# A change to a kernel

A Trainium2 kernel in Tile. Each change is traced through the code before it is run; then its result is given, and at the end why.

## The inputs

From the reference program:

~~~python
D_MODEL = 1024
BATCH = 1
SEQ = 256
DEPTH = 2
N_MIXERS = 2
N_ATTN_LAYERS = (DEPTH + 1) // 2
N_HGRN_LAYERS = DEPTH // 2
ATT_HEADS = 16
ATT_HEAD_DIM = 64
ATT_KV_HEADS = 2
Q_LORA_RANK = 256
IDX_HEADS = 8
IDX_DIM = 128
INDEX_TOPK = 256
Q_BLOCK = 128
ATT_KV_DIM = ATT_KV_HEADS * ATT_HEAD_DIM
ATT_IN_DIM = Q_LORA_RANK + 2 * ATT_KV_DIM + IDX_DIM + IDX_HEADS
HGRN_EXPAND = 128
HGRN_HEADS = D_MODEL // HGRN_EXPAND
HGRN_F_DIM = HGRN_HEADS * HGRN_EXPAND
HGRN_V_DIM = D_MODEL // HGRN_HEADS
HGRN_CHUNK = 64
HGRN_IN_DIM = 2 * HGRN_F_DIM + D_MODEL + D_MODEL
D_FF = -(-8 * D_MODEL // (3 * 256)) * 256
ROPE_THETA = 500000.0
ATT_ROT_DIM = ATT_HEAD_DIM // 4
IDX_ROT_DIM = IDX_DIM // 4
DEEPNORM_ALPHA = (2 * DEPTH) ** 0.25
DEEPNORM_BETA = (8 * DEPTH) ** -0.25
LN_EPS = 1e-5
RMS_EPS = 1e-6
DEPTH_2 = 1
CHUNK = 64
GLA_HEADS = 4
GLA_DK = 128
GLA_DV = 256
GLA_LOWRANK = 16
GLA_GATE_TEMP = 16.0
MLA_HEADS = 8
MLA_Q_LORA = 384
MLA_KV_LORA = 256
MLA_NOPE = 128
def setup_inputs(seed=0):
    out = dict(first_inputs(seed))
    for name, value in second_inputs(seed + 1).items():
        if name != "x":
            out[name + "_2"] = value
    return out
def setup_inputs(seed=0):
    import zlib
    import numpy as np
    out = dict(_drawn_inputs(seed))
    spreads = {}
    factors = {'att_g_cq': 7.5,
     'att_g_ik': 7.673,
     'att_b_ik': 8.0,
     'hgrn_g_norm': 7.647,
     'gla_norm_2': 27.536,
     'q_norm_2': 8.0,
     'kv_norm_2': 8.0,
     'b_gate_2': 8.0,
     'post_mix_norm_2': 3.307,
     'pre_ffn_norm_2': 3.423,
     'post_ffn_norm_2': 17.106,
     'b_a2_2': 3.976}
    for name, (base, spread) in spreads.items():
        noise = np.random.default_rng([zlib.crc32(name.encode()), seed]).standard_normal(out[name].shape)
        drawn = base * np.exp(spread * noise) if base else spread * noise
        out[name] = __import__('jax').numpy.asarray(drawn.astype(out[name].dtype))
    for name, factor in factors.items():
        out[name] = (out[name] * factor).astype(out[name].dtype)
    return out
~~~

## The kernel

This version passes the check below. Parts that the changes do not touch are left out, as marked.

~~~python
import contextlib
import math
import numpy as np
import concourse.bass as bass
from concourse import mybir
F32 = mybir.dt.float32
F32R = mybir.dt.float32r
BF16 = mybir.dt.bfloat16
I32 = mybir.dt.int32
U32 = mybir.dt.uint32
AF = mybir.ActivationFunctionType
ALU = mybir.AluOpType
AX = mybir.AxisListType
P = 128
D = 1024
DFF = 2816
ALPHA = 4.0 ** 0.25
LN_EPS = 1e-5
RMS_EPS = 1e-6
# ... lines 20 to 37 left out
def _consts():
# ... lines 39 to 47 left out
    for l in range(7):
# ... lines 49 to 51 left out
        lev.append(np.where(late, (r >= mid) & (r <= t), (r > t) & (r < mid)))
        if l:
            msk.append(((r % 64 // (2 * h) == t // (2 * h)) & ((r % (2 * h)) < h))[:, :64][:, late[0, :64]])
    lev.append(r <= t)
# ... lines 56 to 65 left out
    off, cols = {}, 0
    for k, v in c.items():
        off[k] = (cols, v.shape[1])
        cols += v.shape[1]
    return np.ascontiguousarray(np.concatenate(list(c.values()), 1).astype(np.float32)), off
CONSTS, OFF = _consts()
class Net:
    def __init__(self, tc, ins, consts, out, ctx):
        self.tc, self.nc, self.ins, self.consts, self.out = tc, tc.nc, ins, consts, out
        pool = lambda name, bufs, **kw: ctx.enter_context(tc.tile_pool(name=name, bufs=bufs, **kw))
        self.cp = pool("cp", 1)
        self.sb = {k: pool(k, n) for k, n in BUFS.items()}
        ps = bass.MemoryType.PSUM
# ... lines 79 to 91 stand in the diff
                    i, last[i.engine].name,
                    mybir.DependencyInfo(mybir.DependencyClass.NoSync, mybir.DependencyReason.DATA), reason="later",
                )
    def tile(self, tag, shape, dt, name):
        return self.sb[tag].tile(list(shape), dt, tag=tag, name=name)
    def w4(self, shape=(P, D), dt=F32, name="w4"):
        return self.tile("w4", shape, dt, name)
    def g4(self, shape=(P, D), dt=F32, name="g4"):
        return self.tile("g4", shape, dt, name)
    def w2(self, s, shape=(P, 512), dt=F32, name="w2"):
        return self.tile("w2a" if s == 0 else "w2b", shape, dt, name)
    def w1(self, s, shape=(P, 256), dt=F32, name="w1"):
        return self.tile("w1a" if s == 0 else "w1b", shape, dt, name)
    def sm(self, s, n=8, dt=F32, name="sm"):
        return self.tile("sma" if s == 0 else "smb", (P, n), dt, name)
    def xt(self, name="xt"):
        return self.tile("xt", (P, 8, P), F32R, name)
    def bank(self, tag, shape=(P, 512), name=None):
        tag = BANKS.get(tag, tag)
        return self.ps[tag].tile(list(shape), F32, tag=tag, name=name or tag)
    def const(self, key, rows=P):
        o, n = OFF[key]
        return self.consts[0:rows, o : o + n]
    def load(self, tile, src, queue=None):
# ... lines 116 to 124 left out
    def row(self, src, tile, queue=None):
        n = src.shape[0]
        return self.load(tile[:, :n], src[None, :].to_broadcast([P, n]), queue)
    def halves(self, hi, lo, src, eng=None):
        self.nc.scalar.activation(hi, src, AF.Copy)
        if eng is None:
            self.nc.vector.tensor_sub(lo, src, hi.bitcast(F32))
            return
        for i in range(0, src.shape[-1], PIECE):
            c = slice(i, min(i + PIECE, src.shape[-1]))
            eng.tensor_sub(lo[:, c], src[:, c], hi[:, c].bitcast(F32))
    def unit(self, view, src, n, key=None):
        raw = self.tile("raw", (P, 1024), F32, "raw")
        hi = self.tile("rhi", (P, 1024), F32R, "rhi")
        lo = self.tile("rlo", (P, 1024), F32R, "rlo")
        self.nc.sync.dma_start(view(raw), src)
        self.halves(hi[:, :n], lo[:, :n], raw[:, :n], self.nc.gpsimd if key in ON_POOL else None)
        return hi, lo
    def group(self, w, c0, cn, K, key=None, k=0):
        KT = K // P
        step = max(1, 1024 // cn)
        res = []
        for k0 in range(k, KT, step):
            kt = min(step, KT - k0)
            hi, lo = self.unit(
                lambda raw: raw[:, : kt * cn].rearrange("p (k n) -> p k n", k=kt),
                w[k0 * P : (k0 + kt) * P, c0 : c0 + cn].rearrange("(k p) n -> p k n", p=P),
                kt * cn, key,
            )
# ... lines 154 to 159 stand in the diff
        mm(out, xh, wl, start=False, stop=False)
        mm(out, xl, wh, start=False, stop=stop)
    def proj(self, out, X, grp, sl=slice(None)):
        n = len(grp)
        for i, (k, wh, wl) in enumerate(grp):
            self.mm3(out, X[0][:, k, :], X[1][:, k, :], wh[:, sl], wl[:, sl], i == 0, i == n - 1)
    def copy(self, out, in_, site):
        if site in ON_ACT:
            self.nc.scalar.activation(out, in_, AF.Copy)
        else:
            self.nc.vector.tensor_copy(out, in_)
    def scaled(self, out, in_, scale, site):
        if site in ON_ACT:
            self.nc.scalar.activation(out, in_, AF.Copy, scale=scale)
        else:
            self.nc.vector.tensor_scalar(out, in_, scale, None, ALU.mult)
    def blocksT(self, blocks, tag="t"):
        tp = self.bank(tag, (P, 4, P))
        for j, b in enumerate(blocks):
            self.nc.tensor.transpose(tp[:, j, :], b, self.ident)
        return tp[:, : len(blocks), :]
    def cols(self, src, a, n):
        return [src[:, (a + j) * P : (a + j + 1) * P] for j in range(n)]
    def splitT(self, src, hi, lo, nb, tag="t"):
        for a in range(0, nb, 4):
            m = min(4, nb - a)
            self.halves(hi[:, a : a + m, :], lo[:, a : a + m, :], self.blocksT(self.cols(src, a, m), tag))
    def newT(self, src, tag="t"):
# ... lines 188 to 193 stand in the diff
        return r
    def rstd(self, s, src, n, eps):
        self.nc.vector.tensor_scalar(src, src, eps, None, ALU.add)
        return self.root(s, src, n)
    def meanvar(self, s, views):
        st = self.sm(s, 12, name="st")
        for i, v in enumerate(views):
            self.nc.vector.bn_stats(st[:, 6 * i : 6 * i + 6], v)
        mv = self.sm(s, 2, name="mv")
        self.nc.vector.bn_aggr(mv, st[:, : 6 * len(views)])
        return mv
    def meansq(self, src, dst, junk, n):
        self.nc.scalar.activation(junk[:, : src.shape[-1]], src, AF.Square, scale=n ** -0.5, accum_out=dst)
    def ln_residual(self, t, ys, g, b):
        nc, X = self.nc, self.X[t]
        for n in range(2):
            h = X[:, n * 512 : (n + 1) * 512]
            nc.vector.scalar_tensor_tensor(h, h, ALPHA, ys[n], ALU.mult, ALU.add)
        mv = self.meanvar(t, [X[:, 0:512], X[:, 512:1024]])
        r = self.rstd(t, mv[:, 1:2], 1, LN_EPS)
        for n in range(2):
            c = slice(n * 512, (n + 1) * 512)
            nc.vector.scalar_tensor_tensor(X[:, c], X[:, c], mv[:, 0:1], g[:, c], ALU.subtract, ALU.mult)
            nc.vector.scalar_tensor_tensor(X[:, c], X[:, c], r, b[:, c], ALU.mult, ALU.add)
    def ln_rows(self, l, i):
        return [self.row(self.ins[k][l, i], self.w4(name=k)) for k in ("ln_g", "ln_b")]
    def norm_heads(self, s, o, heads, d, dst):
        nc = self.nc
        sq = self.w2(s, (P, heads, d), name="sq")
        nc.scalar.activation(sq, o, AF.Square, scale=d ** -0.5)
        ss = self.sm(s, heads, name="ss")
        nc.vector.tensor_reduce(ss, sq, AX.X, ALU.add)
        r = self.rstd(s, ss, heads, RMS_EPS)
        nc.vector.tensor_tensor(
            dst.rearrange("p (h d) -> p h d", h=heads), o, r[:, :heads, None].to_broadcast([P, heads, d]), ALU.mult
        )
    def tables(self, s, o, n, eng):
        nc = self.nc
        pf = self.sm(s, 2, name="pos")
# ... lines 233 to 236 left out
        for t in range(2):
            eng.tensor_scalar(ang[:, t * n : (t + 1) * n], self.inv[:, o : o + n], pf[:, t : t + 1], None, ALU.mult)
        M = 12582912.0
        def rnd(dst, src, c):
            eng.tensor_scalar(dst, src, c, M, ALU.mult, ALU.add)
            eng.tensor_scalar(dst, dst, -M, None, ALU.add)
        def take(src, k, piece):
            if eng is nc.vector:
                eng.scalar_tensor_tensor(r, k, -piece, src, ALU.mult, ALU.add)
                return
            eng.tensor_scalar(tmp, k, piece, None, ALU.mult)
            eng.tensor_tensor(r, src, tmp, ALU.subtract)
        def pieces(value, bits, count):
            res = []
            for _ in range(count):
                e = math.floor(math.log2(value)) - bits + 1
                x = math.floor(value / 2.0 ** e) * 2.0 ** e
                res.append(x)
                value -= x
            return res
        big, small = pieces(math.pi * 4096, 6, 6), pieces(math.pi, 10, 4)
        rnd(k1, ang, 1.0 / (math.pi * 4096))
        src = ang
# ... lines 260 to 263 left out
        src = ang
# ... lines 265 to 269 left out
        eng.tensor_scalar(a, a, 2.0, None, ALU.mult)
        eng.tensor_tensor(a, a, k0, ALU.subtract)
        eng.tensor_tensor(a, a, a, ALU.mult)
        eng.tensor_scalar(a, a, -2.0, 1.0, ALU.mult, ALU.add)
        def finish():
            nc.scalar.activation(s, r, AF.Sin)
            nc.scalar.activation(tmp, r, AF.Sin, scale=0.5)
            eng.tensor_tensor(tmp, tmp, tmp, ALU.mult)
            eng.tensor_scalar(tmp, tmp, -2.0, 1.0, ALU.mult, ALU.add)
            three = lambda x: x.rearrange("p (t n) -> p t n", t=2)
            eng.tensor_tensor(self.cos[:, :, o : o + n], three(tmp), three(a), ALU.mult)
            eng.tensor_tensor(self.sin[:, :, 1, o : o + n], three(s), three(a), ALU.mult)
            eng.tensor_scalar(self.sin[:, :, 0, o : o + n], self.sin[:, :, 1, o : o + n], -1.0, None, ALU.mult)
        return finish
    def rope(self, t, x, heads, half, off, site):
# ... lines 285 to 288 left out
        new = self.w1 if n <= 256 else self.w2
        m1, m2 = (new(t, (P, n), name=k).rearrange("p (h s e) -> p h s e", h=heads, s=2) for k in ("m1", "m2"))
        c = self.cos[:, t, off : off + half]
        s = self.sin[:, t, :, off : off + half]
        e1, e2, e3 = (nc.gpsimd if site + k in ON_POOL else nc.vector for k in "abc")
        e1.tensor_tensor(m1, v, c[:, None, None, :].to_broadcast(sh), ALU.mult)
        e2.tensor_tensor(m2, v[:, :, ::-1, :], s[:, None, :, :].to_broadcast(sh), ALU.mult)
        e3.tensor_tensor(v, m1, m2, ALU.add)
    def setup(self):
# ... lines 298 to 306 stand in the diff
        self.cos = self.cp.tile([P, 2, n], F32, name="cos")
        self.sin = self.cp.tile([P, 2, 2, n], F32, name="sin")
        both = self.load(self.cp.tile([P, P + n], F32, name="ident"), self.consts[:, 0 : P + n], nc.scalar)
        self.ident, self.inv = both[:, :P], both[:, P:]
        self.posi = [self.cp.tile([P, 2], I32, name=f"pos{i}") for i in range(2)]
        for i, (pos, q) in enumerate(((ins["positions"], nc.scalar), (ins["positions_2"], nc.gpsimd))):
            self.load(self.posi[i], pos.rearrange("o (t p) -> p (o t)", p=P), q)
        self.nhalf = self.cp.tile([P, 8], F32, name="nhalf")
# ... lines 315 to 317 left out
        nc.scalar.activation(self.sm(0, 1, name="sin"), self.one, AF.Sin)
        self.negI = self.cp.tile([P, P], BF16, name="negI")
        nc.vector.tensor_scalar(self.negI, self.ident, NEG, None, ALU.mult)
    def turner(self, dst, src=None):
        def turn(t):
            dst[t] = self.newT(self.X[t] if src is None else src[t])
        return turn
    def dsa(self, dst):
        nc, ins = self.nc, self.ins
        w_in, w_uq, w_iq, w_o = (ins[k][0] for k in ("att_w_in", "att_w_uq", "att_w_iq", "att_w_o"))
        gv = self.row(ins["vec_a"], self.w4(name="vec_a"))
        gcq, gik, bik = gv[:, 0:256], gv[:, 256:384], gv[:, 384:512]
        cmask = self.load(self.w4((P, 256), name="cmask"), self.const("cmask"))
# ... lines 331 to 337 stand in the diff
            a = self.bank("dA%d" % t)
            self.proj(a[:, :384], XT[t], w["A"])
# ... lines 340 to 352 stand in the diff
            nc.vector.tensor_copy(kd[:, :, ::3, :], k[:, :, None, :].to_broadcast([P, 2, 2, 64]))
            tp = self.blocksT(self.cols(kd.rearrange("p g s d -> p (g s d)"), 0, 4), T[t])
            self.copy(kT[:, :, :, t * P : (t + 1) * P], tp.rearrange("p (g e) d -> p g e d", g=2), "d_kT")
        def inB(t):
# ... lines 357 to 363 stand in the diff
            nc.vector.tensor_scalar(wi[t], a[:, 256:264], 8 ** -0.5 * 128 ** -0.5, None, ALU.mult)
            ki = self.w1(t, (P, P), name="ki")
            nc.vector.scalar_tensor_tensor(ki, a[:, 128:256], mv[:, 0:1], gik, ALU.subtract, ALU.mult)
            nc.vector.scalar_tensor_tensor(ki, ki, r, bik, ALU.mult, ALU.add)
            self.rope(t, ki[:, None, :], 1, 16, 8, "rx%d" % t)
# ... lines 369 to 376 stand in the diff
        def score(t, n):
            nk = (t + 1) * P
            sc = keep[t][:, 128:384]
            prev = sc if n else cmask[:, 256 - nk :]
            per = 512 // nk
            qiT = self.w2(t, (P, 4, P), name="qiT")
            up(t, n, w["iq"], 1.0, 4, 16, 8, qiT, "ri")
            for h0 in range(0, 4, per):
                a = self.bank("dS%d" % t, (P, per, nk))
                for j in range(per):
                    nc.tensor.matmul(a[:, j, :], qiT[:, h0 + j, :], kiT[:, :nk], start=True, stop=True)
                rl = self.w2(t, (P, per, nk), name="rl")
# ... lines 389 to 392 left out
                for j in range(per):
                    h = 4 * n + h0 + j
                    nc.vector.scalar_tensor_tensor(
                        sc[:, :nk], rl[:, j, :], wi[t][:, h : h + 1], prev[:, :nk], ALU.mult, ALU.add
                    )
                    prev = sc
        def pick(t):
            nk = (t + 1) * P
# ... lines 401 to 403 left out
            for _ in range(8):
                m8 = self.sm(t, 8, name="m8")
                nc.vector.max(m8, src[:, :nk])
                nc.vector.match_replace(work[:, :nk], m8, src[:, :nk], -FMAX)
                src = work
            out = keep[t][:, 384:512].bitcast(BF16)
            nc.vector.tensor_tensor(out[:, :nk], work[:, :nk], sc[:, :nk], ALU.is_ge)
        def query(t, n):
            if n == 0:
                qT[t] = self.w4((P, 8, P), name="qT")
            up(t, n, w["uq"], 0.125, 8, 8, 0, qT[t][:, 4 * n : 4 * n + 4, :], "rq")
        def attend(t, g):
            nk = (t + 1) * P
            per = 512 // nk
# ... lines 418 to 446 stand in the diff
            elif key == "A2":
                w["A"] += self.group(w_in, 0, 384, D, "dsa_A2", 4)
# ... lines 449 to 455 stand in the diff
            if s == 0:
                w["r"] = self.tables(0, 0, 24, nc.vector)
            else:
# ... lines 459 to 478 stand in the diff
        p = self.w2(s, (P, per, nk), name="p")
        for j in range(per):
            nc.scalar.activation(p[:, j, :], L[:, j, :], AF.Exp, bias=nm[:, j : j + 1], accum_out=ss[:, j : j + 1])
# ... lines 482 to 490 stand in the diff
        at = [sum(CHUNKS[:i]) for i in range(len(CHUNKS))]
        last = len(CHUNKS) - 1
        groups, sil, hT = {}, {}, {}
        def group(key, ci, w, *args):
            if (key, ci) not in groups:
                groups[key, ci] = self.group(w, *args)
            return groups[key, ci]
        def first(ci, t):
            cn = CHUNKS[ci]
            a = self.bank("a")
            self.proj(a[:, :cn], HT[t], group("g", ci, wg, at[ci], cn, D))
            sil[ci, t] = self.w2(t, name="sil")
            nc.scalar.activation(sil[ci, t][:, :cn], a[:, :cn], AF.Silu)
        def second(ci, t):
            cn = CHUNKS[ci]
            a = self.bank("a")
            self.proj(a[:, :cn], HT[t], group("u", ci, wu, at[ci], cn, D))
            nc.vector.tensor_mul(sil[ci, t][:, :cn], a[:, :cn], sil[ci, t][:, :cn])
        def turned(ci, t):
            h = hT[ci, t] = (self.w2(t, (P, 4, P), F32R, name="hth"), self.w2(t, (P, 4, P), F32R, name="htl"))
            self.splitT(sil[ci, t], h[0], h[1], CHUNKS[ci] // P)
        def down(ci, t, part):
            cn = CHUNKS[ci]
            grp = group("d", ci, wd[at[ci] : at[ci] + cn, :], 0, 1024, cn)
            half = len(grp) // 2
            for k, wh, wl in grp if ci == last else grp[part * half : part * half + half]:
                for n in (part,) if ci == last else range(2):
                    c = slice(n * 512, (n + 1) * 512)
                    self.mm3(
                        Y[t][n], hT[ci, t][0][:, k, :], hT[ci, t][1][:, k, :], wh[:, c], wl[:, c],
# ... lines 521 to 527 stand in the diff
            middle = [m + x for m, x in zip(middle, ASIDE)]
        self.run(
            " ".join([(HEAD0, HEAD1, HEAD2)[i], *middle, (TAIL0, TAIL1, TAIL2)[i]]),
            {"g": first, "u": second, "h": turned, "d": down, "n": lambda t: finish(t, Y[t]), "z": turn, "x": beside},
        )
    def ffn_ln(self, i, HT, dst, aside=None, scale=None):
        ins = self.ins
        g, b = self.ln_rows(i, 1)
        def finish(t, y):
            self.ln_residual(t, y, g, b)
            if scale is not None:
                src[t] = self.rms_scaled(t, scale)
        src = None if scale is None else [None, None]
        turn = self.turner(dst, src)
        self.ffn(i, HT, ins["ffn_w_gate"][i], ins["ffn_w_up"][i], ins["ffn_w_down"][i], finish, turn, aside)
    def hgrn_bound(self):
        nc, ins = self.nc, self.ins
        lg = [self.w2(0, (8, P), name="lg") for _ in range(2)]
        for i in range(2):
            self.load(lg[i], ins["hgrn_lb_logits"][i].rearrange("(a b) -> a b", b=P))
        mx = self.w2(0, (8, P), name="mx")
# ... lines 549 to 559 left out
    def hgrn_consts(self):
        nc, ins, mx = self.nc, self.ins, self.bound
        stage = [self.w4(name="stage") for _ in range(3)]
        sel = self.load(stage[0][0:8, :], self.const("sel", 8)).rearrange("p (a b) -> p a b", a=8)
        lb = self.w4(name="lb")
        for n in range(2):
            tp = self.bank("t", (P, 4, P))
            for j in range(4):
                nc.tensor.matmul(tp[:, j, :], sel[:, n * 4 + j, :], mx, start=True, stop=True)
            c = slice(n * 512, (n + 1) * 512)
            self.copy(lb[:, c], tp.rearrange("p a b -> p (a b)"), "h_lb")
        lev = self.w4(dt=F32R, name="lev")
        nc.vector.tensor_copy(lev, self.load(stage[1], self.const("lev")))
        msk = self.w1(1, (P, 6, 32), mybir.dt.uint8, name="msk")
        o, n = OFF["msk"]
        both = self.load(stage[2][:, : n + P + 64], self.consts[:, o : o + n + P + 64])
# ... lines 576 to 582 left out
    def hgrn(self, XT, dst):
        nc, ins = self.nc, self.ins
        w_in, w_o = ins["hgrn_w_in"][0], ins["hgrn_w_o"][0]
        lb, lev, msk, suf, id64, gn = self.hgrn_held
        fg, q, v, sg, qT, kT, lf, dg = ([None, None] for _ in range(8))
        def evac(kind, t, n, a):
            c = slice(n * 512, (n + 1) * 512)
# ... lines 590 to 597 left out
            else:
                nc.scalar.activation(o, a, AF.Sigmoid)
                u = self.w2(t, name="u")
                nc.vector.scalar_tensor_tensor(u, o, 1.0, lb[:, c], ALU.subtract, ALU.mult)
                nc.vector.scalar_tensor_tensor(o, o, 2.0 ** -64, u, ALU.max, ALU.subtract)
        def logs(t):
            lf[t] = (self.tile("rhi", (P, D), F32R, "lfh"), self.tile("rlo", (P, D), F32R, "lfl"))
            for n in range(2):
                c = slice(n * 512, (n + 1) * 512)
                x = self.w2(t, name="lf")
                nc.scalar.activation(x, fg[t][:, c], AF.Ln)
                self.halves(lf[t][0][:, c], lf[t][1][:, c], x)
                nc.vector.tensor_scalar(fg[t][:, c], fg[t][:, c], -1.0, 1.0, ALU.mult, ALU.add)
        def turned(t):
            dg[t] = self.sm(t, 8, name="dg")
            qT[t], kT[t] = self.w4((P, 8, P), name="qT"), self.w4((P, 8, P), name="kT")
            for n in range(2):
                c, b = slice(n * 512, (n + 1) * 512), slice(4 * n, 4 * n + 4)
                qk = self.w2(t, (P, 4, P), name="qk")
                nc.gpsimd.tensor_tensor(qk.rearrange("p h d -> p (h d)"), q[t][:, c], fg[t][:, c], ALU.mult)
                nc.vector.tensor_reduce(dg[t][:, b], qk, AX.X, ALU.add)
                self.copy(qT[t][:, b, :], self.blocksT(self.cols(q[t], 4 * n, 4), "hT"), "h_qT")
                self.copy(kT[t][:, b, :], self.blocksT(self.cols(fg[t], 4 * n, 4), "hT"), "h_kT")
        S = [None]
        def state():
            S[0] = self.w4((P, 8, P), name="S")
            for n in range(2):
                c = slice(n * 512, (n + 1) * 512)
                a = self.bank("hE")
                nc.tensor.matmul(a, suf, lf[0][0][:, c], start=True, stop=False)
                nc.tensor.matmul(a, suf, lf[0][1][:, c], start=False, stop=True)
                e = self.w2(0, name="e")
                nc.scalar.activation(e, a, AF.Exp)
                nc.vector.tensor_mul(e, e, fg[0][:, c])
                a = self.bank("hS", (P, 4, P))
# ... lines 633 to 639 left out
        def pair(t, i):
            hs = slice(2 * i, 2 * i + 2)
# ... lines 642 to 645 left out
            eng.tensor_tensor(
                b, id64[:, None, :].to_broadcast([P, 2, 64]),
                dg[t][:, hs].rearrange("p (j o) -> p j o", o=1).to_broadcast([P, 2, 64]), ALU.mult,
            )
            for l0 in range(0, 7 + t, 2):
                m = min(2, 7 + t - l0)
                x = self.bank("hx%d" % (l0 // 2), (P, 2, 2, P), name="lx")
                rhs = lev[:, l0 * P : (l0 + m) * P].rearrange("p (l n) -> p l n", l=m)
                for j in range(2):
                    c = slice((2 * i + j) * P, (2 * i + j + 1) * P)
                    nc.tensor.matmul(x[:, j, :m, :], lf[t][0][:, c], rhs, start=True, stop=False)
                    nc.tensor.matmul(x[:, j, :m, :], lf[t][1][:, c], rhs, start=False, stop=True)
                e = self.w2(l0 // 2 % 2, (P, 2, 2, P), name="e")
                nc.scalar.activation(e[:, :, :m, :], x[:, :, :m, :], AF.Exp)
                for l in range(l0, l0 + m):
                    y = e[:, :, l - l0, :]
                    if l == 7:
                        nc.vector.tensor_mul(y, y, qT[t][:, hs, :])
                        continue
                    nc.vector.tensor_mul(part(y, l, 1), part(y, l, 1), part(qT[t][:, hs, :], l, 1))
                    eng = nc.gpsimd if "h_k%d" % l in ON_POOL else nc.vector
                    eng.tensor_tensor(part(y, l, 0), part(y, l, 0), part(kT[t][:, hs, :], l, 0), ALU.mult)
                lv = self.bank("hv%d" % (l0 // 2), (P, 2, 2, 64), name="lv")
# ... lines 669 to 680 left out
                for l in range(max(l0, 1), min(l0 + m, 7)):
                    m3 = msk[:, l - 1, :].rearrange("p (b e) -> p b e", e=64 >> l)
                    nc.vector.copy_predicated(
                        part(b, l, 1), m3[:, None, :, :].to_broadcast([P, 2] + list(m3.shape[1:])),
# ... lines 685 to 688 left out
            if i % 2 == 0:
                self.ho = self.bank("ho", (P, 4, P), name="o")
# ... lines 691 to 698 left out
        groups, ys, rows, OT = {}, ([], []), [], [None, None]
        at = {"f0": 1024, "f1": 1536, "q0": 0, "q1": 512, "i0": 2048, "i1": 2560, "g0": 3072, "g1": 3584}
        def project(key, t):
            if key not in groups:
                groups[key] = self.group(w_in, at[key], 512, D, "hgrn_" + key)
            a = self.bank("hP")
            self.proj(a, XT[t], groups[key])
            evac(key[0], t, int(key[1]), a)
        def gated(t, n):
            if n == 0:
                OT[t] = (self.xt("oh"), self.xt("ol"))
# ... lines 710 to 747 left out
    def add_rms(self, t, ys, g):
# ... lines 749 to 754 left out
        for n, c in enumerate(cs):
            X = self.X[t][:, c]
            nc.vector.scalar_tensor_tensor(X, yg[n], r, X, ALU.mult, ALU.add)
    def block2(self, XT):
# ... lines 759 to 767 left out
        raw = self.load(self.w1(1, (P, P), name="raw"), self.const("suf64"))
# ... lines 769 to 783 left out
        def low_rank(t, a, n, row, dst):
            ss = self.sm(t, 1, name="ss")
# ... lines 786 to 829 left out
        groups = {}
# ... lines 831 to 837 left out
        def decay(t, part):
# ... lines 839 to 851 left out
            hi, lo = self.w2(t, dt=F32R, name="lah"), self.w2(t, dt=F32R, name="lal")
            self.halves(hi, lo, z)
            a = self.bank("md")
            nc.tensor.matmul(a, suf, hi, start=True, stop=False)
            nc.tensor.matmul(a, suf, lo, start=False, stop=True)
            tp = self.bank("mi", (P, 4, 2))
            for h in range(4):
                nc.tensor.matmul(tp[:, h, :], z[:, h * P : (h + 1) * P], ind, start=True, stop=True)
            nc.scalar.activation(z, a, AF.Exp, scale=1.0 / 16)
            for c in (1, 0):
                nc.vector.scalar_tensor_tensor(kg[t][:, c, :], z, ind[:, c : c + 1], kg[t][:, 0, :], ALU.mult, ALU.mult)
            dec[t] = self.sm(t, 8, name="dec")
            nc.scalar.activation(dec[t], tp.rearrange("p h c -> p (h c)"), AF.Exp, scale=1.0 / 16)
        state, go = [None], {}
        def gla(t, c):
            if c == 0:
                go[t] = [self.bank("mo", (P, 2, 256), name="o") for _ in range(2)]
            o = go[t]
            r = slice(c * 64, (c + 1) * 64)
            S = self.w4((P, 4, 256), name="S")
            for m in range(2):
                a = self.bank("mk", (P, 2, 256), name="kv")
# ... lines 874 to 881 left out
                else:
                    for j in range(2):
                        h = 2 * m + j
                        d = dec[t][:, h * 2 + c : h * 2 + c + 1]
                        nc.vector.scalar_tensor_tensor(
                            S[:, h, :], state[0][:, h, :], d, a[:, j, :], ALU.mult, ALU.add
# ... lines 888 to 892 left out
        def gla_gate(t):
            for n in range(2):
# ... lines 895 to 897 left out
                nc.gpsimd.tensor_tensor(o3, o3, gn[:, None, :].to_broadcast([P, 2, 256]), ALU.mult)
        def gla_norm(t):
            for m in range(2):
                c = slice(m * 512, (m + 1) * 512)
                self.norm_heads(t, go[t][m], 2, 256, v[t][:, c])
                nc.vector.tensor_mul(v[t][:, c], v[t][:, c], sg[t][:, c])
        uq = w("w_uq").rearrange("(k p) (h c) -> p k h c", p=P, c=192)
        ukv = w("w_ukv").rearrange("(k p) (h c) -> p k h c", p=P, c=256)
        def heads_unit(src, k, c0, cn, key):
            hi, lo = self.unit(
                lambda raw: raw[:, : 8 * cn].rearrange("p (h c) -> p h c", h=8), src[:, k, :, c0 : c0 + cn], 8 * cn, key
            )
            return k, hi[:, : 8 * cn], lo[:, : 8 * cn]
        def feat(dst, h, grp, xT, scale, key):
            a = self.bank("mf", (P, 2, 256))
            for j in range(2):
                c = slice((h + j) * P, (h + j + 1) * P)
                for i, (k, wh, wl) in enumerate(grp):
                    xh, xl = (x[:, k, :, :].rearrange("p t n -> p (t n)") for x in xT)
                    self.mm3(a[:, j, :], wh[:, c], wl[:, c], xh, xl, i == 0, i == len(grp) - 1)
            o = dst[:, h % 4 : h % 4 + 2, :]
            self.scaled(o, a, scale, key)
        scale = 192 ** -0.5
        qpT = self.w4((P, 2, 4, P), name="qpT")
        qnT, knT, vm = ([None] * 2 for _ in range(3))
        def heads_group(key, src, n, c0, cn):
            if key not in groups:
                groups[key] = [heads_unit(src, k, c0, cn, "b2_" + key) for k in range(n)]
            return groups[key]
        def q_pe(t):
            a = self.bank("mq")
            self.proj(a, (cqT[0][:, :, t, :], cqT[1][:, :, t, :]), heads_group("qp", uq, 3, 128, 64))
            qp = self.w2(t, (P, 8, 64), name="qp")
            self.scaled(qp, a.rearrange("p (h d) -> p h d", h=8), scale, "qp")
            self.rope(t, qp, 8, 32, 24, "mq%d" % t)
            self.copy(qpT[:, t, :, :], self.blocksT(self.cols(qp.rearrange("p h d -> p (h d)"), 0, 4), "mt"), "qpT")
        def q_nope(h):
            if h % 4 == 0:
                qnT[h // 4] = self.w4((P, 4, 256), name="qnT")
            feat(qnT[h // 4], h, heads_group("qn", uq, 3, 0, 128), cqT, scale, "qn%d" % h)
# ... lines 938 to 941 left out
        def value(t, n):
            if n == 0:
                vm[t] = self.w4(name="vm")
            a = self.bank("mv")
            c = slice(n * 512, (n + 1) * 512)
            self.proj(a, (ckT[0][:, :, t, :], ckT[1][:, :, t, :]), heads_group("vm", ukv, 2, 128, 128), c)
            self.copy(vm[t][:, c], a, "vm%d" % n)
        OM = [None, None]
        def attend(t, b):
            nk = (t + 1) * P
            per = 512 // nk
            if b == 0:
                OM[t] = (self.xt("oh"), self.xt("ol"))
            oT = self.bank("mO", (P, 4, P), name="oT")
            for h0 in range(4 * b, 4 * b + 4, per):
                L = self.bank("mL", (P, per, nk), name="L")
                nc.tensor.matmul(L, mq, mk[:, None, 256 - nk :].to_broadcast([P, per, nk]), start=True, stop=False)
                for j in range(0, per, 2):
                    nc.tensor.matmul(
                        L[:, j : j + 2, :], qpT[:, t, (h0 + j) // 2, :], kpT[:, :, :nk], start=False, stop=False
                    )
                for j in range(per):
                    h = h0 + j
                    nc.tensor.matmul(
                        L[:, j, :], qnT[h // 4][:, h % 4, t * P : (t + 1) * P], knT[h // 4][:, h % 4, :nk],
                        start=False, stop=j == per - 1,
                    )
                pT = self.softmaxT(t, L, per, nk, "m%d" % ((h0 // per) % 2))
                for j in range(per):
                    h = h0 + j
                    for kc in range(t + 1):
                        nc.tensor.matmul(
                            oT[:, h % 4, :], vm[kc][:, h * P : (h + 1) * P], pT[:, j * (t + 1) + kc, :],
                            start=kc == 0, stop=kc == t,
                        )
            c = slice(4 * b, 4 * b + 4)
            self.halves(OM[t][0][:, c, :], OM[t][1][:, c, :], oT)
        gate, rows = [[None, None], [None, None]], {}
        bg, w_gate = w("b_gate"), w("w_gate")
        def gates(i, n, t):
            key, c0 = ("gate", i, n), i * D + n * 512
            if key not in groups:
                groups[key] = self.group(w_gate, c0, 512, D, "b2_gate")
                rows[key] = self.row(bg[c0 : c0 + 512], self.w2(1, name="bg"))
            if n == 0:
                gate[i][t] = self.g4(name="gate")
            a = self.bank("mg")
            self.proj(a, XT[t], groups[key])
            o = gate[i][t][:, n * 512 : (n + 1) * 512]
# ... lines 991 to 995 left out
        def mix_turn(t):
            mT[t] = self.newT(gate[0][t])
        def out(key, X, tag, n, t):
            if (key, n) not in groups:
                groups[key, n] = self.group(w(key), n * 512, 512, D, "b2_" + key)
            a = self.bank(tag)
            self.proj(a, X, groups[key, n])
            return a
        def gla_out(n, t):
            o = gate[0][t][:, n * 512 : (n + 1) * 512]
            nc.vector.tensor_mul(o, out("w_o_gla", vT[t], "mG", n, t), o)
        def mla_out(n, t):
            c = slice(n * 512, (n + 1) * 512)
            g, o = gate[1][t][:, c], gate[0][t][:, c]
            nc.vector.tensor_mul(g, out("w_o_mla", OM[t], "mM", n, t), g)
            nc.vector.tensor_add(o, o, g)
        HT, src, ys, wide = [None, None], [None, None], ([], []), {}
        def mix_out(n, t):
            ys[t].append(out("w_out", mT[t], ("y0", "y1")[t], n, t))
# ... lines 1015 to 1020 left out
        self.run(
            MIX,
            {
                "P": project, "d": decay, "s": gla, "G": gla_gate, "N": gla_norm, "qp": q_pe, "qn": q_nope, "kn": k_nope,
                "vm": value, "a": attend, "g": gates, "vt": gla_turn, "og": gla_out, "om": mla_out, "mt": mix_turn,
                "o": mix_out, "n": close, "z": self.turner(HT, src),
            },
        )
        og = self.row(w("post_ffn_norm"), self.w4(name="og"))
        def finish(t, y):
            self.add_rms(t, y, og)
            for n, q in enumerate((nc.sync, nc.scalar)):
# ... lines 1033 to 1039 stand in the diff
}
ON_ACT = {
    "d_k", "d_kT", "d_relu0", "d_relu1", "d_s0", "d_s1", "d_up00", "d_up10", "d_up11", "d_v", "h_g", "h_kT", "h_lb",
    "h_qT", "ha", "haT", "kg", "kn2", "kn6", "kp", "kpT", "pTm1", "pd0", "pd1", "qg", "qgT", "qn2", "qn4", "qp",
    "sg", "vg", "vm0", "vm1",
}
BANKS = {
    "dA0": "y0", "dA1": "y0", "dB0": "a", "dB1": "y0", "dU0": "a", "dU1": "y0", "dS0": "t", "dS1": "y1", "dT0": "t",
    "dT1": "y1", "dL0": "a", "dL1": "a", "dO0": "t", "dO1": "t", "dP0": "t", "dP1": "y1", "hP": "a", "hT": "t",
    "hE": "a", "hS": "y1", "ho": "y1", "hG": "t", "hx0": "t", "hx1": "t", "hx2": "t", "hx3": "t", "hv0": "y0",
    "hv1": "y0", "hv2": "y1", "hv3": "y1", "mP": "a", "mt": "y0", "mz": "t", "md": "t", "mi": "y1", "mo": "y1",
    "mk": "t", "mf": "a", "mq": "a", "mv": "y0", "mO": "y0", "mL": "a", "mP0": "t", "mP1": "t", "mg": "y1",
    "mG": "y1", "mM": "a",
# ... lines 1053 to 1060 stand in the diff
    "d.1.0.1 d.1.1.0 d.1.1.1"
)
HEAD1 = (
    "g.0.0 u.0.0 Z g.0.1 u.0.1 g.1.0 h.0.0 g.1.1 u.1.0 h.0.1 d.0.0.0 d.0.1.0 d.0.1.1 h.1.0 u.1.1 d.0.0.1 h.1.1 d.1.0.0 "
    "d.1.0.1 d.1.1.0 d.1.1.1"
)
HEAD2 = (
    "g.0.0 u.0.0 Z g.0.1 h.0.0 u.0.1 d.0.0.0 d.0.0.1 g.1.0 g.1.1 h.0.1 u.1.0 d.0.1.0 d.0.1.1 h.1.0 u.1.1 d.1.0.0 h.1.1 "
# ... lines 1069 to 1098 left out
BUFS = dict(raw=4, rhi=9, rlo=9, xt=6, w4=10, g4=4, w2a=4, w2b=4, w1a=5, w1b=5, sma=20, smb=20)
def build(tc, ins, consts, out, stop=None):
    with contextlib.ExitStack() as ctx:
        net = Net(tc, ins, consts, out, ctx)
        net.setup()
        def halt(name):
            if name == stop:
                for t in range(2):
                    tc.nc.sync.dma_start(out[0, t * P : (t + 1) * P, :], net.X[t])
# ... lines 1108 to 1112 left out
        net.ffn_ln(0, H0, X1, [net.angles, net.hgrn_bound, net.hgrn_consts])
# ... lines 1114 to 1119 left out
        net.ffn_ln(1, H1, X2, scale=g)
# ... lines 1121 to 1137 left out
def kernel(**inputs):
# ... lines 1139 to 1151 left out
    out = nc.dram_tensor("out_0_dram", (1, 2 * P, D), F32, kind="ExternalOutput").ap()
# ... lines 1153 to 1156 left out
~~~

## The check

Each version is built for the chip and then run in the instruction-level simulator with its race detector on. The run must end, and the outputs must be finite and agree with the reference within bounds. A version can fail by a data race, a semaphore race, a deadlock, NaN or inf, wrong values, a read of memory that it has not written, or a refusal by the build. The simulator fills memory that was never written with NaN and refuses most reads of bytes that still belong to an earlier tile. Tile gives a tile its slot at its first write; tiles of one tag take their slots in the order in which the code first writes them, while other ready work may be reordered; a deadlock over slots is found when the kernel is built. The race detector takes semaphore waits and drains, with what follows from them, as order. Queue order serves between TensorE's matmuls and transposes, except in the row-tile case below; on another engine it does not order a compute instruction's write after an earlier compute instruction's read, whatever the distance. It also counts as data races, when nothing orders them, two engines on one PSUM bank and 32-partition quadrant, reads included; two matmuls from different row tiles of one tiling mode into one bank and quadrant; and two Pool instructions in which different Q7 cores both read or both write the same 16 partitions, the cores being counted from each operand's start partition. A wait on an engine's compute instruction covers its earlier compute instructions. Most reads of SBUF or PSUM bytes last written under another tensor's name are refused, padding included.

## Change 1, to the kernel above

~~~diff
--- before.py
+++ after.py
@@ -79,13 +79,14 @@
         self.ps = {k: pool("ps" + k, 2, space=ps) for k in ("a", "t", "y0", "y1")}
         self.pin = tc.keep_in_program_order
         self.carried = None
+        self.under = []
     @contextlib.contextmanager
-    def later(self):
+    def later(self, *engines):
         traced = self.nc.cur_bb.bb.instructions
         n = len(traced)
         last = {i.engine: i for i in traced}
         yield
-        engines = {self.nc.vector.engine, self.nc.scalar.engine, self.nc.tensor.engine}
+        engines = {e.engine for e in engines}
         for i in traced[n:]:
             if i.engine in engines and i.engine in last:
                 self.tc.add_manual_dep(
@@ -154,6 +155,17 @@
             for j in range(kt):
                 res.append((k0 + j, hi[:, j * cn : (j + 1) * cn], lo[:, j * cn : (j + 1) * cn]))
         return res
+    def whole(self, w, K):
+        res = []
+        for k in range(K // P):
+            raw = self.tile(("rhi", "rlo")[k % 2], (P, 1024), F32, "whole")
+            self.nc.sync.dma_start(raw, w[k * P : (k + 1) * P, :])
+            res.append(raw)
+        return res
+    def proj4(self, out, xT, grp, sl):
+        n = len(grp)
+        for k, w in enumerate(grp):
+            self.nc.tensor.matmul(out, xT[:, k, :], w[:, sl], start=k == 0, stop=k == n - 1)
     def mm3(self, out, xh, xl, wh, wl, start, stop):
         mm = self.nc.tensor.matmul
         mm(out, xh, wh, start=start, stop=False)
@@ -188,6 +200,10 @@
         X = (self.xt("xh"), self.xt("xl"))
         self.splitT(src, X[0], X[1], 8, tag)
         return X
+    def rstd_aside(self, s, src, n, scale, eps):
+        v = self.sm(s, n, name="rv")
+        self.nc.gpsimd.tensor_scalar(v, src, scale, eps, ALU.mult, ALU.add)
+        return self.root(s, v, n)
     def root(self, s, v, n):
         r = self.sm(s, n, name="rs")
         self.nc.gpsimd.tensor_tensor(r, v, self.nhalf[:, :n], ALU.pow)
@@ -298,9 +314,12 @@
         nc, ins = self.nc, self.ins
         warm = self.w2(1, (P, 1024), BF16, name="warm")
         nc.gpsimd.memset(warm, 0.0)
-        a = self.bank("y1")
-        for i in range(WARM):
-            nc.tensor.matmul(a, warm[:, 0:P], warm[:, 512:1024], start=i == 0, stop=i == WARM - 1)
+        def keep_warm(count):
+            a = self.bank("a")
+            for i in range(count):
+                nc.tensor.matmul(a, warm[:, 0:P], warm[:, 512:1024], start=i == 0, stop=i == count - 1)
+        self.keep_warm = keep_warm
+        keep_warm(WARM)
         self.X = [self.cp.tile([P, D], F32, name=f"x{t}") for t in range(2)]
         self.load(self.X[0], ins["x"][0, 0:P, :], nc.sync)
         n = len(INV)
@@ -331,7 +350,7 @@
         kT = self.w4((P, 2, 2, 256), name="kT")
         kiT = self.w4((P, 256), name="kiT")
         XT, cq, vs, wi, qT, OT = ([None] * 2 for _ in range(6))
-        w = {}
+        w, turned_last = {}, [None]
         keep = [self.w4(name="keep") for _ in range(2)]
         T = ("dT0", "dT1")
         def inA(t):
@@ -340,13 +359,12 @@
             ss = self.sm(t, 1, name="ss")
             n = self.w1(t, name="cqn")
             self.meansq(a[:, :256], ss, n, 256)
-            r = self.rstd(t, ss, 1, RMS_EPS)
+            r = self.rstd_aside(t, ss, 1, 1.0, RMS_EPS)
             nc.vector.scalar_tensor_tensor(n, a[:, :256], r, gcq, ALU.mult, ALU.mult)
             k = self.w1(t, (P, 2, 64), name="k")
             self.copy(k, a[:, 256:384].rearrange("p (g d) -> p g d", g=2), "d_k")
-            c = self.xt("cq")
-            cq[t] = (c[:, 0:2, :], c[:, 2:4, :])
-            self.splitT(n, cq[t][0], cq[t][1], 2, T[t])
+            cq[t] = self.tile("xt", (P, 2, P), F32, "cq")
+            nc.scalar.activation(cq[t], self.blocksT(self.cols(n, 0, 2), T[t]), AF.Copy)
             self.rope(t, k, 2, 8, 0, "rk%d" % t)
             kd = self.w2(t, (P, 2, 4, 64), name="kd")
             nc.gpsimd.memset(kd, 0.0)
@@ -357,7 +375,7 @@
             a = self.bank("dB%d" % t)
             self.proj(a[:, :264], XT[t], w["B"])
             mv = self.meanvar(t, [a[:, 128:256]])
-            r = self.rstd(t, mv[:, 1:2], 1, LN_EPS)
+            r = self.rstd_aside(t, mv[:, 1:2], 1, 1.0, LN_EPS)
             vs[t] = keep[t][:, 0:128]
             self.copy(vs[t], a[:, 0:128], "d_v")
             wi[t] = self.sm(t, 8, name="wi")
@@ -369,8 +387,8 @@
             self.copy(kiT[:, t * P : (t + 1) * P], self.blocksT([ki], T[t])[:, 0, :], "d_kiT")
         def up(t, n, grp, scale, heads, half, off, dst, site):
             a = self.bank("dU%d" % t)
-            self.proj(a, cq[t], grp, slice(n * 512, (n + 1) * 512))
-            s = self.w2(t, name="up")
+            self.proj4(a, cq[t], grp, slice(n * 512, (n + 1) * 512))
+            s = turned_last[0] = self.w2(t, name="up")
             self.scaled(s, a, scale, "d_s%d" % n)
             self.rope(t, s.rearrange("p (h d) -> p h d", h=heads), heads, half, off, "%s%d%d" % (site, t, n))
             self.copy(dst, self.blocksT(self.cols(s, 0, 4), T[t]), "d_up%d%d" % (t, n))
@@ -418,29 +436,38 @@
             nsel = keep[t][:, 384:512].bitcast(BF16)
             if g == 0:
                 OT[t] = (self.xt("oh"), self.xt("ol"))
-            if True:
-                oT = self.bank("dO%d" % t, (P, 4, P), name="oT")
-                for i, h0 in enumerate(range(0, 8, per)):
-                    L = self.bank("dL%d" % t, (P, per, nk), name="L")
+            oT = []
+            def logits(h0, i):
+                L = self.bank("dL%d" % t, (P, per, nk), name="L")
+                for j in range(0, per, 2):
                     nc.tensor.matmul(
-                        L, self.negI, nsel[:, None, :nk].to_broadcast([P, per, nk]), start=True, stop=False
+                        L[:, j : j + 2, :], qT[t][:, g * 4 + (h0 + j) // 2, :], kT[:, g, :, :nk],
+                        start=j == 0, stop=False,
                     )
-                    for j in range(0, per, 2):
+                nc.tensor.matmul(
+                    L, self.negI, nsel[:, None, :nk].to_broadcast([P, per, nk]), start=False, stop=True
+                )
+                return self.softmax(t, L, per, nk, "d%d" % (i % 2))
+            def values(h0, pT):
+                if not oT:
+                    oT.append(self.bank("dO%d" % t, (P, 4, P), name="oT"))
+                for j in range(per):
+                    h = h0 + j
+                    e = (h % 2) * 64
+                    for kc in range(t + 1):
                         nc.tensor.matmul(
-                            L[:, j : j + 2, :], qT[t][:, g * 4 + (h0 + j) // 2, :], kT[:, g, :, :nk],
-                            start=False, stop=j == per - 2,
+                            oT[0][e : e + 64, h // 2, :], vs[kc][:, g * 64 : (g + 1) * 64],
+                            pT[:, j * (t + 1) + kc, :], start=kc == 0, stop=kc == t,
                         )
-                    pT = self.softmaxT(t, L, per, nk, "d%d" % (i % 2))
-                    for j in range(per):
-                        h = h0 + j
-                        e = (h % 2) * 64
-                        for kc in range(t + 1):
-                            nc.tensor.matmul(
-                                oT[e : e + 64, h // 2, :], vs[kc][:, g * 64 : (g + 1) * 64],
-                                pT[:, j * (t + 1) + kc, :], start=kc == 0, stop=kc == t,
-                            )
-                b = slice(g * 4, g * 4 + 4)
-                self.halves(OT[t][0][:, b, :], OT[t][1][:, b, :], oT)
+                if h0 + per == 8:
+                    b = slice(g * 4, g * 4 + 4)
+                    self.halves(OT[t][0][:, b, :], OT[t][1][:, b, :], oT[0])
+            for i, h0 in enumerate(range(0, 8, per)):
+                self.flow(
+                    lambda h0=h0, i=i: logits(h0, i),
+                    lambda p, i=i: self.probsT(t, p, "d%d" % (i % 2)),
+                    lambda pT, h0=h0: values(h0, pT),
+                )
         def load(key):
             if key == "A":
                 w[key] = self.group(w_in, 0, 384, 512, "dsa_A")
@@ -449,7 +476,12 @@
             elif key == "B":
                 w[key] = self.group(w_in, 384, 264, D, "dsa_B")
             else:
-                w[key] = self.group({"iq": w_iq, "uq": w_uq}[key], 0, 1024, 256, "dsa_" + key)
+                w[key] = self.whole({"iq": w_iq, "uq": w_uq}[key], 256)
+        def load_out():
+            nc.gpsimd.tensor_copy(self.sm(1, 1, name="gate"), turned_last[0][:, 0:1])
+            for n in range(2):
+                with self.later(nc.gpsimd):
+                    groups[n] = self.group(w_o, n * 512, 512, D, "dsa_o")
         def turned(t):
             XT[t] = self.newT(self.X[t], T[t])
         def angles(s):
@@ -459,20 +491,28 @@
                 self.angles = self.tables(1, 24, 32, nc.gpsimd)
         steps = {
             "X": lambda t: self.load(self.X[t], ins["x"][0, t * P : (t + 1) * P, :], nc.sync),
-            "w": load, "x": turned, "r": angles, "f": lambda: w["r"](), "A": inA, "B": inB, "s": score, "p": pick, "q": query, "a": attend,
+            "w": load, "x": turned, "W": lambda: self.keep_warm(WARM_X), "r": angles, "f": lambda: w["r"](), "wo": load_out, "F": lambda: self.flow(), "A": inA, "B": inB, "s": score, "p": pick, "q": query, "a": attend,
         }
         groups, ys, rows = {}, ([], []), []
         def out(n, t):
             if not rows:
                 rows.extend(self.ln_rows(0, 0))
-            if n not in groups:
-                groups[n] = self.group(w_o, n * 512, 512, D, "dsa_o")
             ys[t].append(self.bank(("y0", "y1")[t]))
             self.proj(ys[t][n], OT[t], groups[n])
         def close(t):
             self.ln_residual(t, ys[t], *rows)
         self.run(DSA, {**steps, "o": out, "n": close, "z": self.turner(dst)})
-    def softmaxT(self, s, L, per, nk, site):
+    def flow(self, *stages):
+        under = self.under
+        if stages:
+            under.insert(0, [stages[0](), stages[1:]])
+        for i, block in enumerate(list(under)):
+            if i or not stages:
+                for stage in block[1] if not stages else block[1][:1]:
+                    block[0] = stage(block[0])
+                block[1] = block[1][1:] if stages else ()
+        self.under = [b for b in under if b[1]]
+    def softmax(self, s, L, per, nk, site):
         nc = self.nc
         nm, ss, rc = (self.sm(s, 4, name=k) for k in ("nm", "ss", "rc"))
         nc.vector.tensor_reduce(nm[:, :per], L, AX.X, ALU.max, negate=True)
@@ -482,9 +522,13 @@
         nc.vector.reciprocal(rc[:, :per], ss[:, :per])
         for j in range(per):
             self.scaled(p[:, j, :], p[:, j, :], rc[:, j : j + 1], "p" + site)
+        return p
+    def probsT(self, s, p, site):
         pT = self.w2(s, (P, 4, P), name="pT")
         self.copy(pT, self.blocksT(self.cols(p.rearrange("p h k -> p (h k)"), 0, 4), site[0] + "P%d" % s), "pT" + site)
         return pT
+    def softmaxT(self, s, L, per, nk, site):
+        return self.probsT(s, self.softmax(s, L, per, nk, site), site)
     def ffn(self, i, HT, wg, wu, wd, finish, turn=None, aside=None):
         nc = self.nc
         Y = [[self.bank(k) for n in range(2)] for k in ("y0", "y1")]
@@ -521,7 +565,7 @@
                         ci == 0 and k == 0, ci == last and k == len(grp) - 1,
                     )
         def beside(i):
-            with self.later():
+            with self.later(nc.vector, nc.scalar, nc.tensor):
                 aside[i]()
         middle = [MIDDLE.replace("C", str(c)) for c in range(2, last - 1)]
         if aside:
@@ -1033,7 +1077,7 @@
                 c = slice(n * 512, (n + 1) * 512)
                 q.dma_start(self.out[0, t * P : (t + 1) * P, c], self.X[t][:, c])
         self.ffn(2, HT, w("w_ffn_gate"), w("w_ffn_up"), w("w_ffn_down"), finish)
-WARM = 10
+WARM, WARM_X = 10, 13
 PIECE = 256
 ON_POOL = {
     "b2_g0", "b2_kn", "b2_vm", "b2_w_out", "dsa_o", "h_d", "h_k2", "h_k5", "hgrn_f0", "hgrn_q1", "rk0b",
@@ -1053,8 +1097,8 @@
 }
 CHUNKS = [512] * 5 + [256]
 DSA = (
-    "x.0 X.1 x.1 w.A w.A2 r.0 f w.iq A.0 w.B B.0 s.0.0 A.1 B.1 w.uq s.1.0 s.0.1 q.1.0 q.0.0 p.0 s.1.1 q.0.1 a.0.0 "
-    "q.1.1 p.1 a.0.1 a.1.0 a.1.1 o.0.0 o.1.0 n.0 o.0.1 z.0 o.1.1 n.1 r.1"
+    "r.0 f x.0 X.1 x.1 W w.A w.A2 w.iq A.0 w.B B.0 s.0.0 A.1 B.1 w.uq s.1.0 s.0.1 s.1.1 q.0.0 q.0.1 q.1.0 p.0 q.1.1 wo "
+    "a.0.0 a.0.1 p.1 a.1.0 o.0.0 a.1.1 o.1.0 n.0 F o.0.1 z.0 o.1.1 n.1 r.1"
 )
 HEAD0 = (
     "g.0.0 u.0.0 Z g.0.1 h.0.0 g.1.0 g.1.1 u.1.0 u.0.1 h.1.0 d.0.0.0 h.0.1 d.0.0.1 d.0.1.0 u.1.1 d.0.1.1 h.1.1 d.1.0.0 "
~~~

### Trace

1. Hunks in order.
- `Net.__init__` gains `self.under = []`, and `later` takes its engines as arguments.
- `whole` loads [128,1024] F32 tiles under tags `rhi`/`rlo`. `proj4` is a plain F32 matmul chain.
- `rstd_aside` does its affine step on Pool into an `sm` tile.
- Setup warms through bank `a` and keeps `warm` (tag `w2b`) for a later `W` step.
- `inA` makes `cq[t]` one F32 `xt` tile. `inA` and `inB` use `rstd_aside`.
- `up` uses `proj4` and records `turned_last`.
- `attend` is cut into logits, probsT and values, queued through `flow`. The mask matmul now comes last.
- `load` uses `whole`. `load_out` adds a Pool copy and the w_o groups.
- `flow`, `softmax` and `probsT` are new. `beside` names its engines. `WARM_X` is 13, and the DSA string is reordered.

2. `later(*engines)`: does the generator still see engine ids? `{e.engine for e in engines}` with `nc.vector, nc.scalar, nc.tensor` equals the former set. `load_out` passes `nc.gpsimd`, and each traced Pool instruction gets an edge from an earlier Pool instruction. That edge points backwards in the trace, so it forms no cycle of its own.

3. `whole`: K=256 gives k=0 (`rhi`) and k=1 (`rlo`). Rows 0:128 and 128:256 of a [256,1024] weight fill each tile completely. Do slots run short? A makes 2 units and A2 makes 2 (cn=384, step 2, four k tiles each). iq takes one of each tag, B takes 3 units (cn=264, step 3, 8 k tiles), and uq one of each. That is 9 per tag, equal to `rhi=9`. The w_o units are written after `q.1.1` in the string, when every reader of the A, B, iq and uq weights is already traced, so they can take freed slots.

4. `proj4`: `xT[:, k, :]` is [128,128] F32 and `w[:, sl]` is [128,512] F32, giving one 2 KiB bank with start at k=0 and stop at k=1. Both operands are F32 in SBUF. `cq[t]` is [P,2,P], written whole by an ACT copy of `blocksT(..., 0, 2)`, which returns `tp[:, :2, :]`. Every byte read has a writer.

5. `rstd_aside`: are its operands legal for Pool? `ss` and `mv[:, 1:2]` are `sm` tiles in SBUF, not PSUM. The value is src*1+eps, as before, and it reaches `root` through a Tile-tracked tile.

6. `keep_warm`: `warm` is zeroed over all 1024 BF16 columns, and the slices 0:128 and 512:1024 lie inside. Counts 10 and 13 both start and stop properly. The results are never read. The `w2b` slot stays held until `W`, which stands before any printed t=1 use of that tag (`A.1` comes later).

7. `logits`, t=0: nk=128, per=4. The j=0 matmul starts and covers columns 0:256, and its start clears the bits of the whole bank. j=2 without start finds clear bits and overwrites columns 256:512. The negI matmul then adds over all 512. The PSUM page of the Trainium skill gives exactly this behaviour. For t=1, per=2: j=0 covers the full 512 and negI adds. The values are right.

8. `flow`, first trips. Call B1 = (t0,g0,h0=0): under=[B1], i=0 is skipped. B2 (h0=4): under=[B2,B1], B1 runs probsT. B3 (g1,h0=0): B2 probsT, B1 values; B1 is dropped as `block[1]` is empty. B4: B3 probsT, B2 values and halves for g=0, since 4+4==8. By then B1 has written oT blocks 0,1 and B2 blocks 2,3, so the read is complete.

9. Middle: `a.1.0` issues B5..B8 with h0=0,2,4,6. At B5: B4 probsT, B3 values. At B6: B5 probsT, B4 values and halves, so OT[0] is finished before `o.0.0`. Does bank tag `t` (two slots) suffice? oT takes one and the `dP0` transpose the other; `dP1` goes to y1. The two oT tiles of t=0 follow one another. It suffices. Then `a.1.1` issues B9..B12. At B10, B8's values finish g=0. At B11: B10 probsT, B9 values (h0=0, oT block 0). At B12: B11 probsT, B10 values (h0=2, oT block 1). Left over: under=[B12 with (probsT, values), B11 with (values,)].

10. Drain `F`, `flow()` with no stages: does the older block go first? The loop is `for i, block in enumerate(list(under))`, and `under.insert(0, ...)` puts the newest at index 0. So B12 goes first: `for stage in block[1]` runs probsT, then values for h0=6. These write h=6,7, that is `oT[0][e : e + 64, h // 2, :]` with h//2=3. Then `if h0 + per == 8` is 6+2==8, so `self.halves(OT[t][0][:, b, :], OT[t][1][:, b, :], oT[0])` is traced.

11. What does that halves read? All four blocks of oT. Blocks 0 and 1 come from B9 and B10, block 3 from B12. Block 2 belongs to B11 (h0=4, h=4,5), whose values stage is traced only in the next iteration of the drain. No earlier instruction writes `oT[:, 2, :]` of this tile. Tile follows trace dependencies, so it makes B11's matmuls wait for the read, not the reverse. The bank was last used under tag `t` by other tiles, so columns 256:384 still carry another tile's data. The ACT copy `activation(hi, src, AF.Copy)` reads them and is refused.

12. Could `F` be harmless because nothing is left over? Between `a.1.1` and `F` stand only `o.1.0` and `n.0`, and neither calls `flow`. Two blocks remain, so the fault happens on every schedule.

13. Remaining places. The `load_out` copy reads `turned_last[0][:, 0:1]`, written by `scaled` in `q.1.1`. `groups[n]` is set before `o.0.0`. `w2b` with 4 slots: p_k, p_{k-1}, pT_{k-1} and pT_{k-2} at most, so no cycle shows. `xt`: two cq and four OT tiles make 6, once XT is released; `z.0` comes after cq's last use. The bodies of `run` and `root` are partly left out, and nothing rests on them.

14. Weighing: the slot counts show no cycle at build. The certain fault is the drain order, where halves reads oT block 2 of t=1, g=1 before its only writer. The forecast is a refused read of bytes that this tile has not written. Should such a read go through, wrong values would follow.

Verdict before the run: it reads memory that it has not written, or goes out of bounds (chance of passing: 3 in 100).

### Result

The version read memory that it had not written, or went out of bounds.

~~~text
RuntimeError: Attempt to read data for psum tensor oT_1098 (id: 64) accessed memory that's potentially conflicting with
  - oT_919 (line 112, 
~~~

## Trying a fix

Steps 10 and 11 found it: `oT_1098` (id 64) fits the t=1, g=1 tile, and `oT_919`, whose entry is cut after line 112, an earlier holder of its bytes. A repair must drain oldest first; mid-stream trips of `flow` already order their values correctly and stay.

~~~diff
--- before.py
+++ after.py
@@ -507,5 +507,5 @@
         if stages:
             under.insert(0, [stages[0](), stages[1:]])
-        for i, block in enumerate(list(under)):
+        for i, block in enumerate(list(under) if stages else under[::-1]):
             if i or not stages:
                 for stage in block[1] if not stages else block[1][:1]:
~~~

At `F` the reversed list runs the values for h0=4 first, then probsT and values for h0=6, so all four blocks of `oT` have writers before `halves`. With no stages the index is unused. No tile is added; the `w2b` and `y1` demand of the drain is no higher. The remaining risk is a race in later work that the refused read hid, or a slot fault from the changed trace order, which weighs moderately because the build had already passed. Chance of passing: 86 in 100.

The patched version passed the check.

The run confirms the one-line patch in `flow`: the check passed, and the race or slot fault that the forecast allowed for did not appear; the version was not run on a chip. The patch cures the fault. It changes only the order of the drain and keeps the three-stage overlap; only at `F` is the newest block's `probsT` traced after the older block's values. The try says that a repair must drain oldest first; that is one way, and it would be enough that `halves` is traced after the values of both leftover blocks. The pass covers the hunks together and proves none alone.

## Why change 1 failed

The deciding rule comes from the checker: most reads of bytes that still belong to an earlier tile are refused, and the ACT copy in `halves` is such a read. Tile orders by trace, so it could not put the late writer first.

Before the change, `attend` traced each pass's value matmuls in turn and called `halves` after the loop, so every block had its writer. A chip would be harmed as well: by the code's order, stale PSUM would enter `OT[1]` for two heads. That was not run on a chip.

The trace in hindsight. The forecast of the trace was right, and by the real cause. Step 10 decided it by noticing that index 0 holds the newest block; step 11 followed this to block 2, and step 12 closed the escape that nothing might be left over. Recounted, these three steps hold.

The message names an earlier `oT` as a holder of the bytes; the rest of its list is cut off. The patched version, which differs from the failing one only in `flow`, settles for the checker the doubts of steps 3, 9 and 13 about slots. Step 13 is wrong on two points. `root` is not partly left out: its lines all stand in the listing and the diff. `run` is not printed, yet the order of the steps in the `DSA` string, on which steps 8 to 12 rest, is read through it; the message and the passing patch agree with that reading. The trace named no second fault, and the run of the patched version showed none; wrong values in step 14 were only the consequence of the same read.

To carry over. When a kernel's work is deferred through a pipeline list, run the final drain by hand with the real leftover blocks, and check that the shared read is traced after every write to the bytes that it reads.
